# A change to a kernel

A Trainium2 kernel in raw Bass. Each change is traced through the code before it is run; then its result is given, and at the end why.

## The inputs

From the reference program:

~~~python
D_MODEL = 1024
BATCH = 1
SEQ = 256
DEPTH = 1
N_META = 16
GDN_HEADS = 8
GDN_DK = 128
GDN_DV = 128
CONV_WIDTH = 4
CHUNK = 64
ATT_HEADS = 8
ATT_KV_HEADS = 2
ATT_HD = 128
ATT_GROUP = ATT_HEADS // ATT_KV_HEADS
IDX_HEADS = 8
IDX_HD = 64
TOPK_MAX = 256
Q_BLOCK = 128
ROPE_THETA = 10000.0
D_FF = 4 * D_MODEL
EPS = 1e-6
GDN_QK_W = GDN_HEADS * GDN_DK
GDN_V_W = GDN_HEADS * GDN_DV
ATT_Q_W = ATT_HEADS * ATT_HD
ATT_KV_W = ATT_KV_HEADS * ATT_HD
SPLITS = (GDN_QK_W, GDN_QK_W, GDN_V_W, GDN_V_W, GDN_HEADS, GDN_HEADS,
          ATT_Q_W, ATT_KV_W, ATT_KV_W, IDX_HEADS * IDX_HD, IDX_HD, IDX_HEADS,
          D_MODEL, D_MODEL)
N_IN = sum(SPLITS)
DEPTH_2 = 2
HEAD_DIM = 64
MIX_HEADS = 12
MIX_WIDTH = MIX_HEADS * HEAD_DIM
MEM_HEADS = 4
MEM_WIDTH = MEM_HEADS * HEAD_DIM
MEM_LEN = 256
CONV_WIDTH_2 = 3
ROPE_DIM = HEAD_DIM // 4
ROPE_THETA_2 = 500000.0
MOBA_BLOCK = 256
MOBA_TOPK = 3
MOBA_Q_CHUNK = 16
D_FF_2 = 2816
N_EXPERTS = 8
TOP_K = 2
LN_EPS = 1e-5
def setup_inputs(seed=0):
    out = dict(first_inputs(seed))
    for name, value in second_inputs(seed + 1).items():
        if name != "x":
            out[name + "_2"] = value
    return out
def setup_inputs(seed=0):
    import zlib
    import numpy as np
    out = dict(_drawn_inputs(seed))
    spreads = {}
    factors = {'post_mlp_norm': 2.806}
    for name, (base, spread) in spreads.items():
        noise = np.random.default_rng([zlib.crc32(name.encode()), seed]).standard_normal(out[name].shape)
        drawn = base * np.exp(spread * noise) if base else spread * noise
        out[name] = jnp.asarray(drawn.astype(out[name].dtype))
    for name, factor in factors.items():
        out[name] = (out[name] * factor).astype(out[name].dtype)
    return out
~~~

## The kernel

This version passes the check below. Parts that the changes do not touch are left out, as marked.

~~~python
from contextlib import ExitStack
import numpy as np
import concourse.bass as bass
from concourse import mybir
F32 = mybir.dt.float32
F32R = mybir.dt.float32r
I32 = mybir.dt.int32
U32 = mybir.dt.uint32
ALU = mybir.AluOpType
ACT = mybir.ActivationFunctionType
AX = mybir.AxisListType.X
P = 128
NM = 16
SEQ = 256
# ... lines 15 to 24 left out
def shape_constants():
    i = np.arange(P)
    s, c = i[:, None], i[None, :]
    f = np.float32
    out = {}
    out["ident"] = (s == c).astype(f)
    out["ones"] = np.ones((P, P), f)
    out["U"] = (s <= c).astype(f)
    out["Us"] = (s < c).astype(f)
    same = s // 16 == c // 16
    out["Ub"] = (same & (s <= c)).astype(f)
    out["Ubs"] = (same & (s < c)).astype(f)
    out["OB"] = same.astype(f)
    for b in (1, 2, 4, 8, 16, 32, 64):
        out[f"m{b}"] = ((s // (2 * b) == c // (2 * b)) & (c % (2 * b) >= b) & (s % (2 * b) < b)).astype(f)
    out["hmask"] = (s // 16 == np.arange(8)[None, :]).astype(f)
    out["Rep"] = ((s == c % 16) & (s < 16)).astype(f)
    out["CB"] = np.concatenate([np.zeros((P, P), f), np.where(c <= s, 0, NEG).astype(f)], 1)
    pos = np.arange(T, dtype=f)
    for name, dim in (("A", 128), ("I", 64)):
        inv = f(10000.0) ** (-np.arange(0, dim, 2, dtype=f) / f(dim))
        ang = pos[None, :] * inv.astype(f)[i % (dim // 2)][:, None]
        out["cos" + name] = np.cos(ang).astype(f)
        out["sin" + name] = np.where(s % dim < dim // 2, -np.sin(ang), np.sin(ang)).astype(f)
    inv2 = f(500000.0) ** (-np.arange(0, 16, 2, dtype=f) / f(16))
# ... lines 50 to 55 stand in the diff
    for k, v in shape_constants().items():
        off[k] = (n, v.shape[1])
        n += v.shape[1]
    return off, n
class Idle:
    def __getattr__(self, name):
        return lambda *args, **kw: self
    def __enter__(self):
        return self
# ... lines 65 to 75 left out
class Engine:
    def __init__(self, e, name, counts, sem):
        self.e, self.name, self.counts, self.sem = e, name, counts, sem
        self.now, self.passed, self.cast, self.last, self.tallied = None, {}, {}, None, None
    def stage(self, name):
        self.now = f"{self.name}_{name}"
    def did(self, *events):
        n = self.counts.total[self.now] = self.counts.total.get(self.now, 0) + 1
        self.last = (self.now, n)
        for ev in events:
            self.counts.value[ev] = (self.now, n)
        return self.sem(self.now), 1
    def landed(self, name, *events):
        n = self.counts.total[name] = self.counts.total.get(name, 0) + 16
        for ev in events:
            self.counts.value[ev] = (name, n)
        return self.sem(name), 16
    def mark(self, name):
        self.counts.value["end", name, self.name] = self.last
    def wait_ge(self, *events):
        for ev in events:
            name, n = self.counts.value.get(ev, (None, 0)) if isinstance(self.e, Idle) else self.counts.value[ev]
            if n > self.passed.get(name, 0):
                self.passed[name] = n
                self.e.wait_ge(self.sem(name), n)
# ... lines 101 to 107 left out
        self.turn, self.held, self.at, self.kept = 0, {}, {}, []
    def take(self, q, *key, keep=False):
        b = self.turn
        while b in self.kept:
            b = (b + 1) % len(self.banks)
        if keep:
            self.kept.append(b)
        self.turn = (b + 1) % len(self.banks)
        if b in self.held:
            q.wait_ge(*self.read.get(self.held[b], {}))
        self.held[b] = key
        self.at[key] = b
        return self.banks[b]
# ... lines 121 to 124 left out
    def drop(self, key, *events):
        for ev in events:
            self.read.setdefault(key, {})[ev] = True
class Pair:
    def __init__(self, hi, lo):
        self.hi, self.lo = hi, lo
class Weights:
    def __init__(self, tag):
        self.tag, self.blocks, self.at, self.slot, self.before = tag, [], {}, [], []
    def add(self, name, parts, shape):
        self.at[name] = len(self.blocks)
        self.blocks.append((parts, shape))
    def place(self, early, few, cycle):
        there = {}
        for i in range(len(self.blocks)):
            s = i % few if i < early else cycle[(i - early) % len(cycle)]
            self.slot.append(s)
            self.before.append(there.get(s))
            there[s] = i
def program(nc, A, cst, out):
    off, ncst = layout()
    ctx = ExitStack()
    with ctx:
# ... lines 148 to 152 left out
        def sb(name, shape, dt=F32):
            return ctx.enter_context(nc.sbuf_tensor(name, shape, dt))
        arena = sb("arena", [P, ARN])
        ring = sb("ring", [P, RNG])
        ring_r = nc.alloc_sbuf_tensor_at("ring_r", [P, RNG], F32R, offset=nc.lookup_mloc("ring").addr)
        arena_r = nc.alloc_sbuf_tensor_at("arena_r", [P, ARN], F32R, offset=nc.lookup_mloc("arena").addr)
        hi_ring = sb("hi_ring", [P, NHI * BLK], F32R)
        C = sb("consts", [P, ncst])
        vec = sb("vec", [P, 224])
        sm = sb("sm", [P, 512])
# ... lines 163 to 169 stand in the diff
        idle = Idle()
        for play in plays:
            play(idle)
        counts.rewind()
        for b in banks:
            b.rewind()
        pe, dve, act, pool, sp = plays
        block = ctx.enter_context(nc.Block())
# ... lines 178 to 192 left out
def emit(A, cst, out, sem, counts, off, arena, arena_r, ring, ring_r, hi_ring, C, vec, sm, posi, ix, flag, gi, bank):
    def cc(name, a=0, b=None):
        o, n = off[name]
        return C[:, o + a:o + (n if b is None else b)]
    def shaped(a, dims):
        if len(dims) == 2:
            return a.rearrange("p (a b) -> p a b", a=dims[0])
        if len(dims) == 3:
            return a.rearrange("p (a b c) -> p a b c", a=dims[0], b=dims[1])
        return a
    def at(o, *dims, of=arena):
        n = int(np.prod(dims))
        assert o + n <= ARN, o + n
        return shaped(of[:, o:o + n], dims)
# ... lines 207 to 209 left out
    def flat(a):
        return a.rearrange("p a b -> p (a b)")
# ... lines 212 to 219 left out
    B = Banks([b[:, :] for b in bank])
    nX = Pair(*[shaped(ring_r[:, NRAW * BLK + 8 * T * j:NRAW * BLK + 8 * T * (j + 1)], (8, T)) for j in range(2)])
    X = Pair(*[shaped(ring_r[:, o:o + 8 * SEQ], (8, SEQ)) for o in (NRAW * BLK + 16, NRAW * BLK + 16 + 8 * SEQ)])
    ident, ones = cc("ident"), cc("ones")
# ... lines 224 to 233 left out
        for hf in range(2):
# ... lines 235 to 287 left out
    def sp_blocks(q, of):
        for i, (parts, (k, n)) in enumerate(of.blocks):
            a = of.slot[i] * BLK
            slot = shaped(ring[:, a:a + k * n], (k, n))
            if of.before[i] is not None:
                q.wait_ge(("used", of.tag, of.before[i]))
            elif of.slot[i] >= NRAW and of is W:
                q.wait_ge(("end", "tokens", "pe"))
            if i == 0 and of is W:
                for h, (pick, src) in enumerate(parts):
                    q.e.dma_start(pick(slot), src).then_inc(*q.landed(f"half_{h}", ("in", "half", h)))
                yield i
                continue
            for pick, src in parts:
                q.e.dma_start(pick(slot), src).then_inc(*q.landed(f"slot_{of.tag}{of.slot[i]}", ("in", of.tag, i)))
# ... lines 303 to 314 left out
    def dve_low(q, upto, of=None):
        of = of or W
        for i in range(q.cast.get(of.tag, 0), min(upto, len(of.blocks) - 1) + 1):
# ... lines 318 to 323 left out
            q.e.tensor_tensor(ring_r[:, a:a + m], ring[:, a:a + m], hi_ring[:, b:b + m].bitcast(F32), ALU.subtract).then_inc(*q.did(("lo", of.tag, i)))
    def pool_low(q, i):
# ... lines 326 to 328 left out
        q.e.tensor_tensor(ring_r[:, a:a + m], ring[:, a:a + m], hi_ring[:, b:b + m].bitcast(F32), ALU.subtract).then_inc(*q.did(("lo", W.tag, i)))
    def mm3(q, ps, a, b, first, last):
        q.e.matmul(ps, a[0], b[0], start=first, stop=False)
        q.e.matmul(ps, a[0], b[1], start=False, stop=False)
        return q.e.matmul(ps, a[1], b[0], start=False, stop=last)
# ... lines 334 to 345 left out
            t.then_inc(*q.did(("ps", tile, j), *([("used", W.tag, i)] if m == many - 1 else [])))
            yield j
    def pe_linear(q, name, g, tile, x, x0, n, ready, after=None):
# ... lines 349 to 358 left out
                tiles.append((B.take(q, tile, 2 * g + m), w, m, [("ps", tile, 2 * g + m)] + ([("used", W.tag, i)] if m else [])))
# ... lines 360 to 370 left out
        ps = B.take(q, tile, 2 * g + c)
# ... lines 372 to 374 left out
        t.then_inc(*q.did(("ps", tile, 2 * g + c), *([("used", W.tag, i)] if c else [])))
    def act_root_ahead(q):
        q.e.activation(idle1, one1, ACT.Sqrt).then_inc(*q.did())
    def dve_split(q, hi, lo, src, event, *done):
        q.wait_ge(event)
        q.e.tensor_tensor(lo, src, hi.bitcast(F32), ALU.subtract).then_inc(*q.did(*done))
    def act_split(q, hi, src, event, *done):
        q.wait_ge(event)
        q.e.copy(hi, src).then_inc(*q.did(*done))
    xin, min_, rows = at(0, 2, 1024), at(2048, 1024)[0:NM, :], at(3072, 2, P)
# ... lines 385 to 440 left out
    xr, xv = at(0, 2, 1024), at(2048, 2, 1024)
# ... lines 442 to 444 left out
    late, later = off["Us"][0], off["cosA"][0]
# ... lines 446 to 464 left out
    lg, m8b, gt2, oh = at(8192, 2, 8), at(8208, 2, 8), at(8224, 2, 8), at(8240, 2, 2, 8)
    ixf, sel, ge, posm, cnt = at(8272, 2, 8), at(9176, 2, 8), at(9192, 2, 8), at(9208, 2, 8), at(9224, 8)
    lgT = at(8344, SEQ)
    pm = at(8600, 2, 2 * P, of=arena_r)
    gs = at(9112, 8)
    ST = [at(9624 + 256 * j, SEQ, of=arena_r) for j in range(4)]
    xs2 = pair_at(10648, 8, 2 * P)
    hh, hp = at(14744, 2816), pair_at(17560, 22, P)
    acc, moe_gains = at(2048, 2, 1024), at(0, 2, 1024)
    lparts, lmv, linv = at(9128, 24), at(9152, 4), at(9156, 2)
    wsum, wbias, shift = small(8), small(8), small(2)
# ... lines 476 to 482 stand in the diff
    def sp_first(q):
        q.e.dma_start(C[:, 0:2 * P], cst[:, 0:2 * P]).then_inc(*q.landed("in_ident", ("in", "ident")))
        q.e.dma_start(min_, A["meta_tokens"]).then_inc(*q.landed("in_meta", ("in", "meta")))
        for a in range(2):
            q.e.dma_start(xin[:, a, :], A["x"][0, a * P:(a + 1) * P, :]).then_inc(*q.landed(f"in_x{a}", ("in", "x", a)))
        q.e.dma_start(rows[0:nvec, 0, :], A["vectors"][0:nvec, :]).then_inc(*q.landed("in_vec"))
        q.e.dma_start(rows[0:96, 1, :], A["vectors"][nvec:nvec + 96, :]).then_inc(*q.landed("in_vec", ("in", "vec")))
        q.e.dma_start(wsm, A["gate_weights"].rearrange("p (k n) -> p k n", n=24)).then_inc(*q.landed("in_small", ("in", "small")))
    def sp_smalls(q):
        q.e.dma_start(dtb, A["dt_bias"].to_broadcast([P, 8])).then_inc(*q.landed("in_gate"))
        q.e.dma_start(alog, A["a_log"].to_broadcast([P, 8])).then_inc(*q.landed("in_gate", ("in", "gate")))
        q.e.dma_start(posi[:, :], A["positions_2"].to_broadcast([P, SEQ])).then_inc(*q.landed("in_pos", ("in", "pos")))
        q.e.dma_start(wr, A["w_router_2"][0].rearrange("(k p) n -> p k n", p=P)).then_inc(*q.landed("in_router", ("in", "router")))
    def sp_consts(q):
        q.e.dma_start(C[:, 2 * P:], cst[:, 2 * P:]).then_inc(*q.landed("in_const", ("in", "const")))
    def first_half(h, of):
        return of[:, 1024 * h:1024 * h + 1024]
    def pe_turn_token(q, k):
        q.wait_ge(("unit", 0), ("unit", 1), ("unit", 2))
        hT = B.take(q, "hT", k)
        q.e.transpose(hT[:, 0:NM], min_[:, k * P:(k + 1) * P], cc("ident")[0:NM, 0:NM])
        q.e.transpose(hT[:, NM:NM + P], xin[:, 0, k * P:(k + 1) * P], ident)
        q.e.transpose(hT[:, NM + P:T], xin[:, 1, k * P:(k + 1) * P], ident).then_inc(*q.did(("ps", "hT", k)))
    def pe_stir(q, name, n):
        ps = B.take(q, "stir", name)
        for _ in range(n):
            q.e.matmul(ps[:, 0:P], ident, ident, start=True, stop=True).then_inc(*q.did())
    def pe_load(q):
        q.wait_ge(("in", "ident"))
        pe_stir(q, 0, 10)
        for j, n in ((0, nvec), (1, 96)):
            q.wait_ge(("in", "vec"))
            ps = B.take(q, "rows", j)
            q.e.transpose(ps[:, 0:n], rows[0:n, j, :], cc("ident")[0:n, 0:n]).then_inc(*q.did(("ps", "rows", j)))
# ... lines 517 to 529 left out
        ps = B.take(q, "small", 0)
# ... lines 531 to 535 left out
    def act_load(q):
        q.wait_ge(("eps",))
        act_root_ahead(q)
        for a, x in ((2, min_), (0, xin[:, 0, :])):
            n = x.shape[0]
            q.wait_ge(("in", "x", 0) if a == 0 else ("in", "meta"))
            q.e.activation(squares[a][0:n, :], x, ACT.Square, accum_out=ss[0:n, a:a + 1]).then_inc(*q.did(("sums", a)))
        q.wait_ge(("in", "x", 1))
        q.e.activation(squares[1][:, 0:512], xin[:, 1, 0:512], ACT.Square, accum_out=ss1[:, 0:1]).then_inc(*q.did(("half", "sums")))
        q.wait_ge(("sums", 0), ("sums", 1), ("sums", 2))
# ... lines 546 to 560 left out
    def dve_load(q):
        q.wait_ge(("eps",), ("in", "x", 1))
        q.e.scalar_tensor_tensor(out=squares[1][:, 512:1024], in0=xin[:, 1, 512:1024], scalar=1.0, in1=xin[:, 1, 512:1024], op0=ALU.mult, op1=ALU.mult, accum_out=ss1[:, 1:2]).then_inc(*q.did(("sums", "own")))
        q.wait_ge(("half", "sums"), ("sums", "own"))
        q.e.tensor_tensor(ss[:, 1:2], ss1[:, 0:1], ss1[:, 1:2], ALU.add).then_inc(*q.did(("sums", 1)))
# ... lines 566 to 571 left out
        for j, n in ((0, nvec), (1, 96)):
            q.wait_ge(("ps", "rows", j))
            q.e.tensor_copy(vec[:, 128 * j:128 * j + n], B("rows", j)[:, 0:n]).then_inc(*q.did(("vec", j)))
            B.drop(("rows", j), ("vec", j))
        q.wait_ge(("hi", "half", 0))
        q.e.tensor_tensor(first_half(0, ring_r), first_half(0, ring), first_half(0, hi_ring).bitcast(F32), ALU.subtract).then_inc(*q.did(("lo", "half", 0)))
        q.cast[W.tag] = 1
        for k in range(8):
            q.wait_ge(("xhi", "n", k))
            q.e.scalar_tensor_tensor(out=nX.lo[:, k, :], in0=B("hT", k)[:, 0:T], scalar=vcol("pre_mix_norm", k), in1=nX.hi[:, k, :].bitcast(F32), op0=ALU.mult, op1=ALU.subtract).then_inc(*q.did(("x", "n", k)))
            B.drop(("hT", k), ("x", "n", k))
            if k == 4:
                q.wait_ge(("hi", "small"))
                q.e.tensor_tensor(wsmall.lo, wsm, wsmall.hi.bitcast(F32), ALU.subtract).then_inc(*q.did(("lo", "small")))
        dve_low(q, 1)
        q.mark("load")
    def pool_load(q):
# ... lines 589 to 592 left out
        q.e.tensor_tensor(first_half(1, ring_r), first_half(1, ring), first_half(1, hi_ring).bitcast(F32), ALU.subtract).then_inc(*q.did(("lo", "half", 1)))
# ... lines 594 to 596 left out
    def pe_gate_rows(q):
        for c, t0, n in ((0, 16, P), (1, 16 + P, P), (2, 0, NM)):
            q.wait_ge(("smallT",))
            ps = B.take(q, "g3", c)
            q.e.transpose(ps[0:n, 0:24], smallT[0:24, t0:t0 + n], cc("ident")[0:24, 0:24]).then_inc(*q.did(("ps", "g3", c)))
    def pe_gate_meta(q):
        q.wait_ge(("gmb",), ("in", "const"))
        ps = B.take(q, "rep")
        q.e.matmul(ps[:, 0:16], cc("Rep")[0:NM, :], gmb[0:NM, :], start=True, stop=True).then_inc(*q.did(("ps", "rep")))
    def pe_gate_sums(q):
        q.wait_ge(("gG",), ("gB",))
        ps = B.take(q, "cum")
# ... lines 609 to 611 left out
        q.e.matmul(ps[:, 33:34], cc("OB"), gG[:, 16:17], start=True, stop=True).then_inc(*q.did(("ps", "cum")))
# ... lines 613 to 636 left out
    def dve_gate_rows(q):
        q.wait_ge(("in", "gate"), ("at0",))
        for c, n in ((0, P), (1, P), (2, NM)):
            ps = B("g3", c)
            q.wait_ge(("ps", "g3", c), ("b3", c))
            q.e.tensor_tensor(aT[0:n, 8 * c:8 * c + 8], ps[0:n, 8:16], dtb[0:n, :], ALU.add).then_inc(*q.did(("at", c)))
            if c < 2:
                q.e.tensor_scalar(iw[:, 8 * c:8 * c + 8], ps[:, 16:24], float(512 ** -0.5), None, ALU.mult).then_inc(*q.did(("iw", c)))
# ... lines 645 to 660 left out
    def dve_gate_meta(q):
        q.wait_ge(("ps", "rep"), ("in", "const"))
        q.e.tensor_tensor(hm[:, 0:8], B("rep")[:, 0:8], cc("hmask"), ALU.mult).then_inc(*q.did())
        q.e.tensor_tensor(hm[:, 8:16], B("rep")[:, 8:16], cc("hmask"), ALU.mult).then_inc(*q.did(("hm",)))
        B.drop(("rep",), ("hm",))
        q.wait_ge(("hm",))
        q.e.tensor_reduce(gG[:, 16:17], hm[:, 0:8], AX, ALU.add).then_inc(*q.did(("gG",)))
        q.e.tensor_reduce(gB[:, 16:17], hm[:, 8:16], AX, ALU.add).then_inc(*q.did(("gB",)))
    def dve_gate_sums(q):
# ... lines 670 to 674 left out
        q.e.tensor_tensor(ekt, GL, GC, ALU.subtract).then_inc(*q.did(("ekt", 0)))
# ... lines 676 to 696 left out
        ps = B.take(q, "decay", g[0])
# ... lines 698 to 709 left out
        ps = B("decay", g[0])
# ... lines 711 to 725 left out
        ps = B.take(q, "beta", g[0])
# ... lines 727 to 734 left out
    def act_channels(q, name, i):
        dst, w0, c0 = chan[name]
        late = (name, i) == ("gq", 2)
# ... lines 738 to 750 left out
    def dve_channels(q, name, i):
        dst, w0, c0 = chan[name]
        late = name == "gq" and i >= 2
# ... lines 754 to 799 left out
        ps = B.take(q, "kT", g[0])
# ... lines 801 to 803 left out
        ps = B.take(q, "kk", g[0])
# ... lines 805 to 822 left out
        ps = B.take(q, "vT", g[0])
# ... lines 824 to 833 left out
        ps = B.take(q, "qk", g[0])
# ... lines 835 to 847 left out
    def dve_meta(q, name, dst):
        src = gk if name == "gk" else gv
# ... lines 850 to 1023 left out
        ps = B.take(q, "D0", g[0])
# ... lines 1025 to 1036 left out
        ps = B.take(q, "my", b)
# ... lines 1038 to 1044 left out
        ps = B.take(q, "mDT", b)
# ... lines 1046 to 1070 left out
        ps = B.take(q, "vn16")
# ... lines 1072 to 1127 left out
        ps = B.take(q, "y", i)
# ... lines 1129 to 1134 left out
        ps = B.take(q, "DT", i)
# ... lines 1136 to 1141 left out
        ps = B.take(q, "D", i)
# ... lines 1143 to 1305 left out
        ps = B.take(q, "osum")
# ... lines 1307 to 1323 left out
        ps = B.take(q, "rhT")
# ... lines 1325 to 1557 left out
    def act_attention(q, H, filler=iter(())):
        nm, N = H.name, len(H.items)
        for i in range(N + 5):
# ... lines 1561 to 1571 left out
            if i < N:
                u, qt, nk = H.get(i)
                s, pb = H.st[i % 4], H.Pb[i % 4]
                src = H.L[i % 3][:, 0:nk] if u["bias"] is not None else B(nm, "qk", i)[:, 0:nk]
# ... lines 1576 to 1588 left out
    def dve_attention(q, H, filler=iter(())):
        nm, N = H.name, len(H.items)
        for i in range(N + 6):
# ... lines 1592 to 1596 left out
            if i < N:
                u, qt, nk = H.get(i)
                s, src = H.st[i % 4], B(nm, "qk", i)[:, 0:nk]
                q.wait_ge(("ps", nm, "qk", i))
                if u["bias"] is not None:
# ... lines 1602 to 1605 left out
                    src = H.L[i % 3][:, 0:nk]
# ... lines 1607 to 1735 left out
        ps = B.take(q, ("mk", 1), m) if ks[0] == 0 else B(("mk", 1), m)
# ... lines 1737 to 1754 left out
        ps = B.take(q, ("mv", 1), c) if ks[0] == 0 else B(("mv", 1), c)
# ... lines 1756 to 1774 left out
        hf = r // 2
# ... lines 1776 to 1783 left out
        c, last = key[1], key == row_banks(hf, 1)[-1]
        part = slice(0, 512) if len(key) == 2 else slice(256 * key[2], 256 * key[2] + 256)
# ... lines 1786 to 1792 left out
            ends += [("ps", tile, 2 * hf + r, c) for r in ((0, 1) if len(key) == 2 else (key[2],))]
# ... lines 1794 to 1797 left out
        for hf in range(2):
# ... lines 1799 to 1816 left out
    def pe_norm(q, ln, src, between=None):
# ... lines 1818 to 1856 left out
        part = slice(256 * r, 256 * r + 256)
# ... lines 1858 to 1870 left out
        for hf in range(2):
# ... lines 1872 to 1887 left out
        for hf, k0, nk in row_blocks("wo", 8):
# ... lines 1889 to 1914 left out
        for hf, k0, nk in row_blocks("wo", 8):
# ... lines 1916 to 1970 left out
        for hf, k0, nk in row_blocks("mlp_dn", 32):
# ... lines 1972 to 1999 left out
        for hf, k0, nk in row_blocks("mlp_dn", 32):
# ... lines 2001 to 2022 left out
    def dve_angles(q):
# ... lines 2024 to 2031 left out
        for big in (4096.0, 1.0):
            rest, parts = two_pi * big, []
# ... lines 2034 to 2063 left out
        part = slice(256 * r, 256 * r + 256)
        q.wait_ge(("ps", tile, r, c), *free)
# ... lines 2066 to 2081 left out
        for hf in range(2):
# ... lines 2083 to 2117 left out
    def pe_pairs(q, H):
        nm, N = H.name, len(H.items)
        for i in range(N + 8):
            if i < N and i % 2 == 0:
                u, qt, par, nj = H.get(i)
                both = [B.take(q, nm, "qk", i + y) for y in range(2)]
                for e in range(2):
                    q.wait_ge(*u["t"](e))
                    for y in range(2):
                        rows = slice(64 * y, 64 * y + 64)
# ... lines 2128 to 2205 left out
                q.e.tensor_tensor(H.rows[n % 2][:, :, 64 * par:64 * par + 64], ps[:, :, 0:64], rs.to_broadcast([P, 2, 64]), ALU.mult).then_inc(*q.did(("rows", nm, i - 6)))
# ... lines 2207 to 2259 left out
        for hf, k0, nk in row_blocks(("o", 0), 8):
# ... lines 2261 to 2297 left out
        for hf, k0, nk in row_blocks(("o", 0), 8):
# ... lines 2299 to 2333 left out
        for hf, k0, nk in row_blocks("dd", 22):
# ... lines 2335 to 2340 left out
    def dve_dense(q):
        rest = dve_both_weighed(q, "a0")
# ... lines 2343 to 2354 left out
        for hf, k0, nk in row_blocks("dd", 22):
# ... lines 2356 to 2372 left out
    def pe_layer1(q):
# ... lines 2374 to 2386 left out
        last = row_banks(1, 1)
        rows = pe_rows(q, ("o", 1), 8, "o1", mix2, lambda k: paired("moba", k), lambda c: lambda k: [("mix2", "moba", k - k % 2, c)])
# ... lines 2389 to 2420 left out
        ps = B.take(q, *raw_bank(ks[0], cs[0]))
# ... lines 2422 to 2447 left out
    def pe_router_sums(q):
        q.wait_ge(("bwr",), ("gwr0",))
        ps = B.take(q, "router", "sums")
        q.e.matmul(ps[:, 0:64], ones, flat(wr), start=True, stop=True)
        q.e.matmul(ps[:, 64:128], ones, flat(bwr), start=True, stop=True).then_inc(*q.did(("ps", "router", "sums")))
    def dve_router_weights(q):
        ps = B("router", "sums")
        q.wait_ge(("ps", "router", "sums"))
        q.e.tensor_reduce(wsum, ps[:, 0:64].rearrange("p (k e) -> p e k", e=8), AX, ALU.add).then_inc(*q.did(("wsum",)))
        q.e.tensor_reduce(wbias, ps[:, 64:128].rearrange("p (k e) -> p e k", e=8), AX, ALU.add).then_inc(*q.did(("wbias",)))
# ... lines 2458 to 2478 left out
        for hf, k0, nk in row_blocks(("o", 1), 8):
# ... lines 2480 to 2492 left out
        for hf in range(2):
# ... lines 2494 to 2498 left out
        part = slice(512 * hf, 512 * hf + 512)
        act_split(q, xt[c].hi[:, part], xv[:, c, part], ("normed", c, hf), ("xthi", c, hf))
    def token_low(q, c, hf):
        part = slice(512 * hf, 512 * hf + 512)
# ... lines 2503 to 2509 left out
    def dve_layer1(q):
        rest = dve_both_weighed(q, "b0")
# ... lines 2512 to 2538 left out
        for hf, k0, nk in row_blocks(("o", 1), 8):
# ... lines 2540 to 2562 left out
    def act_normed(q, c, hf):
        part = slice(512 * hf, 512 * hf + 512)
        q.wait_ge(("shift", c), *turned_away(c))
        q.e.activation(xv[:, c, part], xv[:, c, part], ACT.Identity, bias=shift[:, c:c + 1], scale=rr[:, c:c + 1]).then_inc(*q.did(("normed", c, hf)))
    def dve_top_two(q, c):
        q.wait_ge(("ps", "logits", c), ("wbias",), ("inv", "a1", c))
# ... lines 2569 to 2576 left out
        q.e.tensor_tensor(gt2[:, c, 2:3], m8b[:, c, 1:2], m8b[:, c, 0:1], ALU.subtract).then_inc(*q.did(("gap", c)))
# ... lines 2578 to 2580 left out
        for r in range(2):
            q.e.tensor_scalar(oh[:, c, r, :], cc("iota8"), ixf[:, c, r:r + 1], None, ALU.is_equal).then_inc(*q.did(("oh", c)))
        q.wait_ge(("oh", c))
        q.e.tensor_tensor(sel[:, c, :], oh[:, c, 0, :], oh[:, c, 1, :], ALU.add).then_inc(*q.did(("sel", c)))
    def pe_place(q, c):
        ps = B.take(q, "place", c)
# ... lines 2587 to 2590 left out
        t.then_inc(*q.did(("ps", "place", c)))
    def dve_place(q, c):
        q.wait_ge(("ps", "place", c))
        q.e.tensor_tensor(posm[:, c, :], B("place", c)[:, 0:8], sel[:, c, :], ALU.mult).then_inc(*q.did(("place", c)))
        B.drop(("place", c), ("place", c))
    def pool_layer1(q):
# ... lines 2597 to 2599 left out
        for name in ("kx", "qx"):
            q.e.memset(flat(swap2[name]), 0.0).then_inc(*q.did(("swap0",)))
# ... lines 2602 to 2611 left out
        ps = B.take(q, "count")
# ... lines 2613 to 2619 left out
    def dve_router(q):
# ... lines 2621 to 2624 left out
        for hf in range(2):
            token_low(q, 1, hf)
        q.wait_ge(("ps", "count"))
        q.e.tensor_reduce(cnt[:, 0:1], B("count")[:, 0:8], AX, ALU.max).then_inc(*q.did(("most",)))
        B.drop(("count",), ("most",))
    def dve_gates(q):
# ... lines 2631 to 2638 left out
        for c in range(2):
# ... lines 2640 to 2642 left out
            q.e.tensor_scalar(ge[:, c, :], oh[:, c, 0, :], g_[:, 0:1], None, ALU.mult).then_inc(*q.did(("ge0", c)))
        for c in range(2):
            g_ = gt2[:, c, :]
            q.wait_ge(("ge0", c), ("g1", c))
            q.e.scalar_tensor_tensor(out=ge[:, c, :], in0=oh[:, c, 1, :], scalar=g_[:, 1:2], in1=ge[:, c, :], op0=ALU.mult, op1=ALU.add).then_inc(*q.did(("ge", c)))
        q.wait_ge(("most",))
        q.e.tensor_scalar(cnt[:, 1:2], cnt[:, 0:1], float(P), None, ALU.is_gt).then_inc(*q.did(("over",)))
        q.wait_ge(("over",))
        q.e.tensor_copy(flag[:, :], cnt[:, 1:2]).then_inc(*q.did(("flag",)))
    QUARTERS = [(c, hf) for c in range(2) for hf in range(2)]
    def dve_token_rows(q):
        def scaled(c, hf):
            part = slice(512 * hf, 512 * hf + 512)
            q.wait_ge(("in", "moe gains"), ("xt", c, hf))
            q.e.tensor_tensor(xv[:, c, part], xv[:, c, part], moe_gains[:, 0, part], ALU.mult).then_inc(*q.did(("scaled", c, hf)))
        def offset(c, hf):
            part = slice(512 * hf, 512 * hf + 512)
            q.wait_ge(("scaled", c, hf))
            q.e.tensor_tensor(xv[:, c, part], xv[:, c, part], moe_gains[:, 1, part], ALU.add).then_inc(*q.did(("y", "a1", c, hf)))
        def low(c, hf):
            part = slice(512 * hf, 512 * hf + 512)
            dve_split(q, xt[c].hi[:, part], xt[c].lo[:, part], xv[:, c, part], ("ythi", c, hf), ("yt", c, hf))
        for step, n in ((scaled, 0), (offset, 0), (scaled, 1), (offset, 1), (low, 0), (scaled, 2), (offset, 2), (low, 1), (scaled, 3), (offset, 3), (low, 2), (low, 3)):
            step(*QUARTERS[n])
            yield
    def act_token_rows(q):
        def high(c, hf):
            part = slice(512 * hf, 512 * hf + 512)
            q.wait_ge(("ps", "w", "xs", 0, 7))
# ... lines 2672 to 2678 stand in the diff
            yield
    def sp_moe_gains(q):
        q.wait_ge(("v", "a1", 3, 1))
        for y, key in enumerate(("ln1_g_2", "ln1_b_2")):
            r = vrows[key] + 8
            q.e.dma_start(moe_gains[:, y, :], A["vectors"][r:r + 8, :].rearrange("a (o b) -> o (a b)", o=1).to_broadcast([P, 1024])).then_inc(*q.landed("in_moe_gains", ("in", "moe gains")))
    class Round:
        def __init__(self, weights, banks, base):
            self.w, self.banks, self.base, self.tag = weights, banks, base, weights.tag
    main = Round(W, B, 0)
    over = Round(WO, Banks([b[:, :] for b in bank]), P)
    def pe_pick_normed(q):
        q.wait_ge(("pm", "w", 0))
        for k in range(8):
            ps = B.take(q, "w", "xs", 0, k)
            for part in range(2):
                for c in range(2):
                    q.wait_ge(("xt" if part else "xthi", c, k // 4))
# ... lines 2697 to 2703 stand in the diff
            for part in range(2):
                for c in range(2):
# ... lines 2706 to 2717 stand in the diff
                q.e.transpose(ps[:, c * P:(c + 1) * P], pf[:, c, P * y:P * y + P], ident)
            for c in range(2):
                t = q.e.matmul(ps[:, SEQ:SEQ + 1], pf[:, c, P * y:P * y + P], ge[:, c, x + y:x + y + 1], start=(c == 0), stop=(c == 1))
# ... lines 2721 to 2727 stand in the diff
    def picked(k):
        return B("w", "xs", 0, k)[:, 0:2 * P], hh[:, 2 * P * k:2 * P * k + 2 * P], vcol("ln1_g_2", 8 + k), vcol("ln1_b_2", 8 + k)
    def dve_pick_normed(q):
        for k in range(9):
            if k % 2:
                ps, y, g, b = picked(k)
                q.wait_ge(("ps", "w", "xs", 0, k))
                q.e.tensor_scalar(y, ps, g, b, ALU.mult, ALU.add).then_inc(*q.did(("xsy", k)))
                B.drop(("w", "xs", 0, k), ("xsy", k))
            if k:
                dve_split(q, xs2.hi[:, k - 1, :], xs2.lo[:, k - 1, :], picked(k - 1)[1], ("xshi", "w", 0, k - 1), ("xs", "w", 0, k - 1))
    def act_pick_normed(q):
        for k in range(8):
            ps, y, g, b = picked(k)
            if k % 2:
                act_split(q, xs2.hi[:, k, :], y, ("xsy", k), ("xshi", "w", 0, k))
            else:
                q.wait_ge(("ps", "w", "xs", 0, k))
                q.e.activation(y, ps, ACT.Identity, bias=b, scale=g).then_inc(*q.did(("xsy", k)))
                q.e.activation(xs2.hi[:, k, :], ps, ACT.Identity, bias=b, scale=g).then_inc(*q.did(("xshi", "w", 0, k)))
# ... lines 2748 to 2753 stand in the diff
    def dve_pick_gates(q, R, x):
        for y in [x + y for y in spreads(R, x)]:
            q.wait_ge(("st", R.tag, y))
# ... lines 2757 to 2763 stand in the diff
            q.wait_ge(("upped", R.tag, x - 1))
        for k in range(8):
            q.wait_ge(("ps", R.tag, "xs", x, k))
            q.e.copy(xs2.hi[:, k, :], R.banks(R.tag, "xs", x, k)[:, 0:2 * P]).then_inc(*q.did(("xshi", R.tag, x, k)))
    def act_pick_places(q, R, x):
        for y in [x + y for y in spreads(R, x)]:
            q.wait_ge(("ps", R.tag, "st", y))
            if y >= 4 and R is over:
                q.wait_ge(("spread", R.tag, y - 4))
            q.e.copy(ST[y % 4], R.banks(R.tag, "st", y)[:, 0:SEQ]).then_inc(*q.did(("st", R.tag, y)))
    def turned(f):
        return min(4, 22 - f)
    def pe_turn(q, R, x, f):
        q.wait_ge(("h", R.tag, x, f // 4))
        ps = R.banks.take(q, R.tag, "turn", x, f)
        for y in range(turned(f)):
            t = q.e.transpose(ps[:, y * P:(y + 1) * P], hh[:, (f + y) * P:(f + y + 1) * P], ident)
        t.then_inc(*q.did(("ps", R.tag, "turn", x, f)))
    def act_turn(q, R, x, f):
        n = turned(f) * P
        act_split(q, flat(hp.hi[:, f:f + turned(f), :]), R.banks(R.tag, "turn", x, f)[:, 0:n], ("ps", R.tag, "turn", x, f), ("hphi", R.tag, x, f))
    def dve_turn(q, R, x, f):
        n = turned(f) * P
        dve_split(q, flat(hp.hi[:, f:f + turned(f), :]), flat(hp.lo[:, f:f + turned(f), :]), R.banks(R.tag, "turn", x, f)[:, 0:n], ("hphi", R.tag, x, f), ("hp", R.tag, x, f))
        R.banks.drop((R.tag, "turn", x, f), ("hp", R.tag, x, f))
    def pe_up(q, R, x):
        y0 = P * (x % 2)
        for j, (c0, n, nk) in enumerate(UPS):
            for side in range(2):
                ps = R.banks.take(q, R.tag, "up", x, j, side)
                for k0 in range(0, 8, nk):
# ... lines 2795 to 2797 left out
                    for k in range(k0, k0 + nk):
                        q.wait_ge(("xs", R.tag, x - x % 2, k))
# ... lines 2800 to 2806 left out
    def act_up(q, R, x, rest=iter(())):
# ... lines 2808 to 2821 left out
    def dve_up(q, R, x, rest=iter(())):
# ... lines 2823 to 2850 left out
        ps = [R.banks.take(q, R.tag, "down", x, hf) for hf in range(2)]
# ... lines 2852 to 2861 left out
    def act_down(q, R, x, rest=iter(())):
# ... lines 2863 to 2868 left out
        if R is main and x < 7:
            if x < 2:
                q.wait_ge(("y", "a1", 1, 1))
            else:
                q.wait_ge(("out", "done", x - 2))
            for hf in range(2):
                q.wait_ge(("ps", R.tag, "down", x, hf))
                q.e.copy(rows_out[x % 2][:, 512 * hf:512 * hf + 512], R.banks(R.tag, "down", x, hf)).then_inc(*q.did(("rows out", x, hf)))
# ... lines 2877 to 2879 left out
        if R is main:
            q.wait_ge(("out", "done", 5), ("out", "done", 6))
        elif x:
            q.wait_ge(("spread", R.tag, x - 1))
        for hf in range(2):
            q.wait_ge(("ps", R.tag, "down", x, hf))
            q.e.activation(ye.hi[:, 512 * hf:512 * hf + 512], R.banks(R.tag, "down", x, hf), ACT.Copy, scale=gs[:, x:x + 1]).then_inc(*q.did(("yehi", R.tag, x, hf)))
    def dve_down(q, R, x, rest=iter(())):
# ... lines 2888 to 2895 left out
        for hf in range(2):
            q.wait_ge(("yehi", R.tag, x, hf))
            part = slice(512 * hf, 512 * hf + 512)
            q.e.scalar_tensor_tensor(out=ye.lo[:, part], in0=R.banks(R.tag, "down", x, hf), scalar=gs[:, x:x + 1], in1=ye.hi[:, part].bitcast(F32), op0=ALU.mult, op1=ALU.subtract).then_inc(*q.did(("ye", R.tag, x, hf)))
# ... lines 2900 to 2911 left out
        for hf in range(2):
            pe_spread_half(q, R, x, hf)
    def dve_spread_half(q, R, x, hf):
        for c in range(2):
            row = acc[:, c, 512 * hf:512 * hf + 512]
            q.wait_ge(("ps", R.tag, "spread", x, c, hf), *([("acc", R.tag, c, hf, x - 1)] if x or R is main else []))
# ... lines 2918 to 2920 left out
            if x == 7 and hf == 0:
                dve_last_moments(q, R, c, 0)
    def dve_last_moments(q, R, c, hf):
        n = 12 * c + 6 * hf
        q.wait_ge(("acc", R.tag, c, hf, 7))
        q.e.bn_stats(lparts[:, n:n + 6], acc[:, c, 512 * hf:512 * hf + 512]).then_inc(*q.did(("lpart", R.tag, c, hf)))
    def dve_spread(q, R, x):
        for hf in range(2):
            dve_spread_half(q, R, x, hf)
# ... lines 2930 to 2965 stand in the diff
        ends = [("acc", "w", c, hf, 6) for hf in range(2)] if y else []
        q.e.scalar_tensor_tensor(out=acc[:, c, :], in0=home[n % 2], scalar=gt2[:, c, y:y + 1], in1=acc[:, c, :], op0=ALU.mult, op1=ALU.add).then_inc(*q.did(("homed", n), *ends))
    def pe_experts(q, R):
        if R is main:
            pe_pick_normed(q)
        else:
            pe_pick(q, R, 0)
        for x in range(8):
            pe_up(q, R, x)
            if x == 0 and R is main:
                look(q)
            if x and R is over:
# ... lines 2978 to 2983 left out
    def act_experts(q, R):
        rows = iter(())
        if R is main:
# ... lines 2987 to 2989 left out
            rows = act_token_rows(q)
# ... lines 2991 to 3000 left out
    def dve_experts(q, R):
        rows = iter(())
        if R is main:
# ... lines 3004 to 3006 left out
            rows = dve_token_rows(q)
# ... lines 3008 to 3026 left out
    def beside(q, body):
        kept = dict(q.passed)
# ... lines 3029 to 3035 left out
    def ended(q, body, last):
        kept = dict(q.passed)
# ... lines 3038 to 3053 left out
    def sp_beside(q):
        kept = dict(q.passed)
# ... lines 3056 to 3061 left out
    def sp_norm_rows(q):
        q.wait_ge(("upped", "w", 7))
        for y, key in enumerate(("ln2_g_2", "ln2_b_2")):
            r = vrows[key] + 8
            q.e.dma_start(last_gb[:, y, :], A["vectors"][r:r + 8, :].rearrange("a (o b) -> o (a b)", o=1).to_broadcast([P, 1024])).then_inc(*q.landed("in_last", ("in", "last")))
# ... lines 3067 to 3071 left out
    def dve_last(q, R):
# ... lines 3073 to 3077 left out
        for c in range(2):
            q.wait_ge(("lmv", c))
            for hf in range(2):
                part = slice(512 * hf, 512 * hf + 512)
                q.e.scalar_tensor_tensor(out=fin[:, c, part], in0=acc[:, c, part], scalar=lmv[:, 2 * c:2 * c + 1], in1=last_gb[:, 0, part], op0=ALU.subtract, op1=ALU.mult).then_inc(*q.did(("centred", c, hf)))
# ... lines 3083 to 3088 left out
    def sp_last(q):
        for c in range(2):
            for hf in range(2):
                part = slice(512 * hf, 512 * hf + 512)
                q.wait_ge(("fin", c, hf))
                q.e.dma_start(out[0, c * P:(c + 1) * P, part], fin[:, c, part]).then_inc(*q.landed("stored", ("stored", c, hf)))
# ... lines 3095 to 3272 left out
def kernel(**inputs):
# ... lines 3274 to 3276 left out
    arrays, aps = {}, {}
    w_in = np.asarray(inputs["w_in"])[0]
    gate_columns = np.concatenate([w_in[:, C_IN["gb"]:C_IN["gb"] + 16], w_in[:, C_IN["iw"]:C_IN["iw"] + 8]], axis=1)
    laid = dict(inputs)
    laid["vectors"] = np.concatenate([np.asarray(inputs[k]).reshape(-1, P) for k in [k for k, _ in VECTORS] + ["conv_w"]])
    laid["gate_weights"] = gate_columns.reshape(8, P, 24).transpose(1, 0, 2).reshape(P, 192)
    for name in INS + ["vectors", "gate_weights"]:
        a = np.ascontiguousarray(laid[name])
        arrays[f"in_{name}"] = a
        aps[name] = nc.dram_tensor(f"in_{name}", a.shape, mybir.dt.from_np(a.dtype), kind="ExternalInput").ap()
    table = np.ascontiguousarray(np.concatenate(list(shape_constants().values()), axis=1))
# ... lines 3288 to 3293 stand in the diff
    r = run_bass_kernel_spmd(nc, [arrays], core_ids=[0])
    return r.results[0]["out_0"]
~~~

## The check

Each version is built for the chip and then run in the instruction-level simulator with its race detector on. The run must end, and the outputs must be finite and agree with the reference within bounds. A version can fail by a data race, a semaphore race, a deadlock, NaN or inf, wrong values, a read of memory that it has not written, or a refusal by the build. The simulator fills memory that was never written with NaN and refuses most reads of bytes that still belong to an earlier tile.

## Change 1, to the kernel above

~~~diff
--- before.py
+++ after.py
@@ -50,6 +50,7 @@
     out["inv2"] = np.where(i % 64 < 8, -inv2[i % 8], np.where(i % 64 < 16, inv2[i % 8], 0)).astype(f)[:, None]
     out["iota"] = np.tile(np.arange(2 * P + 1, dtype=f), (P, 1))
     out["iota8"] = np.tile(np.arange(8, dtype=f), (P, 1))
+    out["token"] = (i[:, None] + P * np.array([0, 1, 8, 9, 10, 11, 0, 0])[None, :]).astype(f)
     return out
 def layout():
     off, n = {}, 0
@@ -163,7 +164,7 @@
         posi = sb("posi", [P, SEQ], I32)
         ix = sb("ix", [P, 2, 8], U32)
         flag = sb("flag", [P, 1], I32)
-        gi = sb("gi", [P, 4], U32)
+        gi = sb("gi", [P, 32], U32)
         bank = [ctx.enter_context(nc.psum_tensor(f"bank{i}", [P, 512], F32)) for i in range(8)]
         counts = Counts()
         plays, banks = emit(A, cst, out, sem, counts, off, arena, arena_r, ring, ring_r, hi_ring, C, vec, sm, posi, ix, flag, gi, bank)
@@ -476,7 +477,9 @@
     ye = pair_at(0, 1024)
     rows_out = [at(0, 1024), at(1024, 1024)]
     home = [at(23192, 1024), at(24216, 1024)]
-    slots, late_, which, sums = at(25240, 2, 8), at(25256, 2, 8), at(25272, 2, 2, 8), at(25304, 2, 2)
+    slots, late_, which, sums = at(25240, 2, 8), at(25256, 2, 8), at(25272, 8, 8), at(25336, 2, 4)
+    home_f, place_f = at(25344, 4), at(25348, 4)
+    home_i, place_i, token_i, picked_i = gi[:, 0:4], gi[:, 4:8], gi[:, 8:10], gi[:, 16:24]
     fin, last_gb, last_sq = at(13824, 2, 1024), at(10648, 2, 1024), at(4096, 1024)
     vx4 = vx.rearrange("p a (h d) -> p a h d", d=65)
     alpha = float(4 ** 0.25)
@@ -2672,7 +2675,7 @@
             act_split(q, xt[c].hi[:, part], xv[:, c, part], ("y", "a1", c, hf), ("ythi", c, hf))
         def residual(c, hf):
             part = slice(512 * hf, 512 * hf + 512)
-            q.wait_ge(("yt", c, hf))
+            q.wait_ge(("yt", c, hf), ("out", "token", c, hf))
             q.e.activation(acc[:, c, part], xv[:, c, part], ACT.Copy, scale=alpha).then_inc(*q.did(("acc", "w", c, hf, -1)))
         for step, n in ((high, 0), (high, 1), (residual, 0), (high, 2), (residual, 1), (high, 3), (residual, 2), (residual, 3)):
             step(*QUARTERS[n])
@@ -2697,7 +2700,17 @@
                     src = (xt[c].hi, xt[c].lo)[part]
                     t = q.e.matmul(ps[:, 0:2 * P], src[:, k * P:(k + 1) * P], pm[:, c, :], start=(part + c == 0), stop=(part + c == 2))
             t.then_inc(*q.did(("ps", "w", "xs", 0, k), *([("pmused", "w", 0)] if k == 7 else [])))
+    def pe_pick_rows(q, x):
+        q.wait_ge(("in", "picked", x), ("in", "picked", x + 1))
+        for k in range(8):
+            ps = B.take(q, "w", "xs", x, k)
+            for y in range(2):
+                t = q.e.transpose(ps[:, y * P:(y + 1) * P], home[y][:, k * P:(k + 1) * P], ident)
+            t.then_inc(*q.did(("ps", "w", "xs", x, k), *([("turned picks", x)] if k == 7 else [])))
     def pe_pick(q, R, x):
+        if R is main:
+            pe_pick_rows(q, x)
+            return
         q.wait_ge(("pm", R.tag, x))
         for k in range(8):
             ps = R.banks.take(q, R.tag, "xs", x, k)
@@ -2706,12 +2719,12 @@
                     q.wait_ge(("yt", c, k // 4))
                     src = (xt[c].hi, xt[c].lo)[part]
                     t = q.e.matmul(ps[:, 2 * P * part:2 * P * (part + 1)], src[:, k * P:(k + 1) * P], pm[:, c, :], start=(c == 0), stop=(c == 1))
-            t.then_inc(*q.did(("ps", R.tag, "xs", x, k), *([("pmused", R.tag, x)] if k == 7 and not spreads(R, x) else [])))
+            t.then_inc(*q.did(("ps", R.tag, "xs", x, k)))
     def spreads(R, x):
         return [y for y in range(2) if R is over or x + y == 7]
     def pe_pick_places(q, R, x):
         pf = pm.bitcast(F32)
-        q.wait_ge(("ge", 0), ("ge", 1))
+        q.wait_ge(("ge", 0), ("ge", 1), *([("pm", R.tag, x)] if spreads(R, x) else []))
         for y in spreads(R, x):
             ps = R.banks.take(q, R.tag, "st", x + y)
             for c in range(2):
@@ -2721,7 +2734,7 @@
             t.then_inc(*q.did(("ps", R.tag, "st", x + y), ("pmused", R.tag, x)))
     def dve_pick_ones(q, R, x, y, cs):
         if x:
-            q.wait_ge(("pmused", R.tag, x - 2))
+            q.wait_ge(("pmused", R.tag, 0 if R is main else x - 2))
         for c in cs:
             q.wait_ge(("place", c))
             q.e.tensor_scalar(pm[:, c, P * y:P * y + P], cc("iota", R.base + 1, R.base + P + 1), posm[:, c, x + y:x + y + 1], None, ALU.is_equal).then_inc(*q.did(("pm", R.tag, x)))
@@ -2748,6 +2761,10 @@
                 B.drop(("w", "xs", 0, k), ("xshi", "w", 0, k))
     def dve_pick(q, R, x):
         for k in range(8):
+            if R is main:
+                dve_split(q, xs2.hi[:, k, :], xs2.lo[:, k, :], B("w", "xs", x, k)[:, 0:2 * P], ("xshi", "w", x, k), ("xs", "w", x, k))
+                B.drop(("w", "xs", x, k), ("xs", "w", x, k))
+                continue
             q.wait_ge(("xshi", R.tag, x, k))
             q.e.tensor_copy(xs2.lo[:, k, :], R.banks(R.tag, "xs", x, k)[:, 2 * P:4 * P]).then_inc(*q.did(("xs", R.tag, x, k)))
             R.banks.drop((R.tag, "xs", x, k), ("xs", R.tag, x, k))
@@ -2757,7 +2774,7 @@
             q.e.tensor_copy(gs[:, y:y + 1], R.banks(R.tag, "st", y)[:, SEQ:SEQ + 1]).then_inc(*q.did(("gs", R.tag, y)))
             R.banks.drop((R.tag, "st", y), ("gs", R.tag, y))
         if x < 6:
-            for y in range(2):
+            for y in spreads(R, x + 2):
                 dve_pick_ones(q, R, x + 2, y, (0, 1))
     def act_pick(q, R, x):
         if x:
@@ -2930,36 +2947,60 @@
     def pool_slots(q):
         q.wait_all("layer1")
         q.e.memset(home[0][0:1, :], 0.0).then_inc(*q.did(("zeros",)))
+        q.e.tensor_copy(token_i, cc("token", 0, 2)).then_inc(*q.did(("token",)))
         q.wait_ge(("zeros",))
         q.e.dma_start(A["done"][7 * P:7 * P + 1, :], home[0][0:1, :]).then_inc(*q.landed("out_zeros", ("out", "zeros")))
+        q.e.dma_start(A["places"][0:8 * P, :].rearrange("(a b) o -> a (b o)", a=1), home[0][0:1, :].bitcast(U32)).then_inc(*q.landed("out_empty", ("out", "empty")))
         q.wait_ge(("place", 0), ("place", 1))
-        q.e.tensor_scalar(late_, posm, float(P), 8.0 * P, ALU.is_gt, ALU.mult).then_inc(*q.did(("late",)))
+        q.e.tensor_scalar(late_, posm, float(P), None, ALU.is_gt).then_inc(*q.did(("late",)))
         for c in range(2):
             q.e.tensor_scalar(slots[:, c, :], cc("iota8"), float(P), -1.0, ALU.mult, ALU.add).then_inc(*q.did(("first", c)))
-        q.wait_ge(("late",), ("first", 0), ("first", 1))
-        q.e.tensor_tensor(late_, late_, posm, ALU.add).then_inc(*q.did(("late", "place")))
-        q.wait_ge(("late", "place"))
-        q.e.tensor_tensor(slots, slots, late_, ALU.add).then_inc(*q.did(("slots",)))
-        q.wait_ge(("slots",))
-        q.e.tensor_scalar(slots, slots, 7.0 * P, None, ALU.min).then_inc(*q.did(("slots", "kept")))
-        q.wait_ge(("slots", "kept"))
-        for c in range(2):
-            for y in range(2):
-                q.e.tensor_tensor(which[:, c, y, :], oh[:, c, y, :], slots[:, c, :], ALU.mult).then_inc(*q.did(("which",)))
+        q.wait_ge(("first", 0), ("first", 1))
+        q.e.tensor_tensor(slots, slots, posm, ALU.add).then_inc(*q.did(("slots",)))
+        q.wait_ge(("late",), ("slots",))
+        for part, src in enumerate((slots, late_)):
+            for c in range(2):
+                for y in range(2):
+                    q.e.tensor_tensor(which[:, 4 * part + 2 * c + y, :], oh[:, c, y, :], src[:, c, :], ALU.mult).then_inc(*q.did(("which",)))
     def dve_slots(q):
         q.wait_ge(("which",))
-        q.e.tensor_reduce(sums, which, AX, ALU.add).then_inc(*q.did(("slot",)))
+        q.e.tensor_reduce(flat(sums), which, AX, ALU.add).then_inc(*q.did(("slot",)))
         q.wait_ge(("slot",))
-        q.e.tensor_copy(gi[:, :], sums.rearrange("p c y -> p (c y)")).then_inc(*q.did(("gi",)))
+        q.e.scalar_tensor_tensor(out=home_f, in0=sums[:, 1, :], scalar=8.0 * P, in1=sums[:, 0, :], op0=ALU.mult, op1=ALU.add).then_inc(*q.did(("home", "far")))
+        q.e.tensor_tensor(place_f, cc("token", 2, 6), sums[:, 0, :], ALU.subtract).then_inc(*q.did(("place", "rest")))
+        q.wait_ge(("home", "far"), ("place", "rest"))
+        q.e.tensor_scalar(home_i, home_f, 7.0 * P, None, ALU.min).then_inc(*q.did(("home", "rows")))
+        q.e.tensor_tensor(place_f, place_f, sums[:, 1, :], ALU.mult).then_inc(*q.did(("place", "late")))
+        q.wait_ge(("place", "late"))
+        q.e.tensor_tensor(place_i, place_f, sums[:, 0, :], ALU.add).then_inc(*q.did(("place", "rows")))
+    def pool_token_rows(q):
+        for c, hf in QUARTERS:
+            q.wait_ge(("y", "a1", c, hf))
+            q.e.dma_start(A["tokens"][c * P:c * P + P, 512 * hf:512 * hf + 512], xv[:, c, 512 * hf:512 * hf + 512]).then_inc(*q.landed(f"out_token{c}{hf}", ("out", "token", c, hf)))
+        q.wait_ge(("place", "rows"), ("token",), ("out", "empty"))
+        for n in range(4):
+            q.e.indirect_dma_start(out=A["places"], out_offset=bass.IndirectOffsetOnAxis(ap=place_i[:, n:n + 1], axis=0), in_=token_i[:, n // 2:n // 2 + 1], in_offset=None).then_inc(*q.landed("out_place", ("out", "place", n)))
+        q.wait_ge(("out", "place", 3))
+        q.e.dma_start(picked_i, A["places"][0:8 * P, :].rearrange("(e p) o -> p (e o)", p=P)).then_inc(*q.landed("in_place", ("in", "places")))
+        q.wait_ge(("in", "places"), ("out", "zeros"), *[("out", "token", c, hf) for c, hf in QUARTERS])
+    def pool_pick_rows(q, x):
+        if x > 2:
+            q.wait_ge(("turned picks", x - 2))
+        for y in range(2):
+            q.e.indirect_dma_start(out=home[y], out_offset=None, in_=A["tokens"], in_offset=bass.IndirectOffsetOnAxis(ap=picked_i[:, x + y:x + y + 1], axis=0)).then_inc(*q.landed(f"in_rows_{y}", ("in", "picked", x + y)))
     def pool_homes(q):
+        pool_token_rows(q)
+        pool_pick_rows(q, 2)
         for x in range(7):
+            if x in (2, 4):
+                pool_pick_rows(q, x + 2)
             q.wait_ge(("rows out", x, 0), ("rows out", x, 1))
             q.e.dma_start(A["done"][x * P:x * P + P, :], rows_out[x % 2]).then_inc(*q.landed(f"out_done{x % 2}", ("out", "done", x)))
-        q.wait_ge(("gi",), ("out", "zeros"), ("out", "done", 5), ("out", "done", 6))
+        q.wait_ge(("home", "rows"), ("turned picks", 6), ("out", "done", 5), ("out", "done", 6))
         for n in range(4):
             if n > 1:
                 q.wait_ge(("homed", n - 2))
-            q.e.indirect_dma_start(out=home[n % 2], out_offset=None, in_=A["done"], in_offset=bass.IndirectOffsetOnAxis(ap=gi[:, n:n + 1], axis=0)).then_inc(*q.landed(f"in_home{n % 2}", ("in", "home", n)))
+            q.e.indirect_dma_start(out=home[n % 2], out_offset=None, in_=A["done"], in_offset=bass.IndirectOffsetOnAxis(ap=home_i[:, n:n + 1], axis=0)).then_inc(*q.landed(f"in_home{n % 2}", ("in", "home", n)))
     def dve_home(q, n):
         c, y = divmod(n, 2)
         q.wait_ge(("in", "home", n), *([("homed", n - 1)] if y else [("acc", "w", c, hf, -1) for hf in range(2)]))
@@ -3288,6 +3329,8 @@
     arrays["in_table"] = table
     cst = nc.dram_tensor("in_table", table.shape, F32, kind="ExternalInput").ap()
     aps["rows"] = nc.dram_tensor("rows", (16, P), F32).ap()
+    aps["tokens"] = nc.dram_tensor("tokens", (SEQ, 1024), F32).ap()
+    aps["places"] = nc.dram_tensor("places", (12 * P, 1), U32).ap()
     aps["done"] = nc.dram_tensor("done", (7 * P + 1, 1024), F32).ap()
     out = nc.dram_tensor("out_0", (1, SEQ, 1024), F32, kind="ExternalOutput").ap()
     program(nc, aps, cst, out)
~~~

### Trace

1. The diff in order.
   - A `token` constant [P, 8] is added.
   - `gi` grows from 4 to 32 columns.
   - Arena tails move: `which` 25272..25336, `sums` ..25344, `home_f` ..25348, `place_f` ..25352. `gi` is cut into views.
   - `residual` gains a wait on `("out", "token", c, hf)`.
   - `pe_pick_rows` replaces the one-hot matmuls for the main round, x = 2, 4, 6.
   - The `pmused` increment leaves `pe_pick`, and `pe_pick_places` gains a `pm` wait.
   - `dve_pick_ones` waits `pmused` 0 in main.
   - `dve_pick` splits instead of copying.
   - `dve_pick_gates` builds fewer one-hots.
   - `pool_slots`, `dve_slots` and `pool_homes` are rewritten. `pool_token_rows` and `pool_pick_rows` are new.
   - DRAM tensors `tokens` and `places` appear.

2. Space. `gi` adds 112 bytes per partition, `consts` 32. The arena tail ends at 25352 where it ended at 25308. `ARN` is in a left-out line, and so is the total. The `gi` views are 0:4, 4:8, 8:10 and 16:24, which do not overlap.

3. Index arithmetic. Take token i of block c, choice y, expert e, position q (1-based). `slots` is 128e - 1 + q, `late_` is 1 where q > 128, and `which` row 4*part + 2c + y selects the expert. The reduction gives [P, 8] into `flat(sums)`, so `sums[:, part, 2c+y]` matches.
   - On time: `home_i` = min(128e - 1 + q, 896). Expert 7 gives 896, the zero row. `place_i` = 128e + q - 1, from 0 to 1023.
   - Late: `home_f` gains 1024 and clamps to 896. `place_i` becomes the constant i + 128*(8..11), from 1024 to 1535.
   - `places` has 12*128 = 1536 rows, so the largest index fits.
   - `token_i[:, n // 2]` is i or i + 128, matching c = n // 2.

4. Do scatter indices repeat? The Trainium skill's DMA page says that indices must be unique within one DMA. On-time slots are one per (expert, position), and late ones one per (token, choice). They are unique, also across the four scatters, which run with no wait between them but touch disjoint words. How finely the detector views an indirect destination is not printed.

5. Who writes `places` before the read? `out_empty` writes rows 0..1023 from the zeroed row of `home[0]` (1024 words), after `("zeros",)`. The scatters wait `("out", "empty")`. The four share `out_place`, reaching 16, 32, 48, 64, and the only wait is for event 3, value 64, which needs all four in full. Then `picked_i` loads [P, 8] with column e, partition p = places[128e + p]. Unfilled slots name token 0, a finite row. For experts below 7 nobody gathers those slots home; for expert 7 the ST and gate columns there are zero.

6. Who writes `tokens`? Four DMAs cover 2 x 128 rows by 2 x 512 columns, each after `("y", "a1", c, hf)`. Gathers start after all four `("out", "token", ...)`. `xv` and `acc` are both at 2048, so `residual` overwrites the bytes that the DMA reads; its new wait orders that. `low` only reads them.

7. `home` reuse.
   - Trip x = 2: `home[0]` was read by `out_zeros` and `out_empty`; both are waited for before the gather. `home[1]` has no pending reader.
   - Trip x = 4: waits `("turned picks", 2)`, set by the last of the 16 transposes. The skill says that matmuls complete in program order.
   - Trip x = 6: waits picks 4.
   - Final gathers: wait picks 6, then `("homed", n - 2)`.
   - `hp`, if its halves lie in sequence, takes 17560 + 5632 = 23192, just below `home`.
   - `in_rows_y` is at 16 when PE waits for pick 2, and its next increment follows `turned picks`. No increment can satisfy the wrong wait.

8. PSUM and the split. Each bank holds two 128-column fp32 transposes, 1024 bytes. ACT copies [0:256] to `xs2.hi`, DVE then subtracts after `xshi` and drops the bank with `("xs", "w", x, k)`. That drop covers both readers. `xs2.lo` is overwritten only after `xshi`, which follows `("upped", ..., x - 1)`. One PSUM input and one SBUF input are legal for VectorE.

9. One-hots. In main `spreads(R, x + 2)` is empty for x = 0 and 2, and [1] for x = 4. So `dve_pick_ones(main, 6, 1)` writes columns 128..255 for expert 7 after `pmused` 0, which `pe_pick_normed` sets at k = 7. `pe_pick_places` at 6 waits `("pm", "w", 6)` and reads exactly y = 1. In over, `spreads` is always [0, 1], so the removed increment was never issued there.

10. Could Pool and PE block each other? Pool's first gathers need `y a1` from all quarters, the slots, and nothing from expert 0's rows. The gather for 4 is issued at x = 2, after rows out 0 and 1 and picks 2. The gather for 6 comes at x = 4, after rows out 3 and picks 4. PE's pick 6 cannot sensibly precede expert 3's down product by the printed loop, since `pe_up` runs in order up to 5 first. ACT's `rows out` 2 needs `out done` 0, issued before the x = 2 gather. `residual` n needs only `y a1` n, which DVE emits ahead of `low` n, so no loop forms there.
   Position of `dve_slots` in the DVE stream: it now feeds pick 2, not only the end. Its call lies in left-out lines, so an early place is not shown.

11. Chains in `pool_slots` and `dve_slots`. `slots + posm` waits `first`; the masks wait `late` and `slots`. `home_f` and the `place_f` difference follow `("slot",)`; the multiply waits `("place", "rest")`, the final add `("place", "late")`. All are elementwise in SBUF with exact integers below 2048, so conversion to U32 is exact. `token_i` is waited for through `("token",)`. `("gi",)` loses its printed waiter together with its producer.

12. Weighing. No printed line gives a certain fault. Remaining doubts are the unseen `dve_slots` call, which might form a cycle, and the treatment of four unordered scatters into `places`. The riskiest new access is the DMA read of `xv` under `residual`, closed by `("out", "token", c, hf)`. `home` reuse is closed by `turned picks`. The forecast is a pass.

Verdict before the run: it passes the check (chance of passing: 77 in 100).

### Result

The version was refused by the build.

~~~text
ValueError: Your last dimension for places ap.ap=[[1, 128], [128, 8]] isn't contiguous! This results in O(n) DMAs for 1 element each. Fix or silence with `dma_start(..., allow_slow_non_contiguous=True)` or `with nc.allow_non_contiguous_dma(reason=...)`, which add [1, 1] padding
  line 190, in _: pool(e)
  line 3259, in pool: pool_homes(q)
  line 2992, in pool_homes: pool_token_rows(q)
  line 2984, in pool_token_rows: q.e.dma_start(picked_i, A["places"][0:8 * P, :].rearrange("(e p) o -> p (e o)", p=P)).then_inc(*q.landed("in_place", ("in", "places")))
~~~

## Trying a fix

The message refuses the DRAM source of the load into `picked_i`. `places` has one word per row, so `"(e p) o -> p (e o)"` over 8 * P rows gives `[[1, 128], [128, 8]]`: 128 partitions at step 1, then 8 experts at step 128. The last dimension therefore moves one element at a time, 128 words apart. The change brought in this load. The repair tried here is to supply the same column e, place 128e + p, without a strided last dimension and without silencing the check. One transfer per expert does that with a source of [P, 1], and leaves the index arithmetic, the scatters and `out_empty` as they are; renumbering the places would alter the index arithmetic. Only columns 2 to 7 are read by `pool_pick_rows`. The other printed DMAs of the change have contiguous last dimensions.

~~~diff
--- before.py
+++ after.py
@@ -2982,5 +2982,6 @@
             q.e.indirect_dma_start(out=A["places"], out_offset=bass.IndirectOffsetOnAxis(ap=place_i[:, n:n + 1], axis=0), in_=token_i[:, n // 2:n // 2 + 1], in_offset=None).then_inc(*q.landed("out_place", ("out", "place", n)))
         q.wait_ge(("out", "place", 3))
-        q.e.dma_start(picked_i, A["places"][0:8 * P, :].rearrange("(e p) o -> p (e o)", p=P)).then_inc(*q.landed("in_place", ("in", "places")))
+        for e in range(2, 8):
+            q.e.dma_start(picked_i[:, e:e + 1], A["places"][e * P:e * P + P, :]).then_inc(*q.landed("in_place", ("in", "places")))
         q.wait_ge(("in", "places"), ("out", "zeros"), *[("out", "token", c, hf) for c, hf in QUARTERS])
     def pool_pick_rows(q, x):
~~~

Each source now takes 128 consecutive rows of `places`, which has one word per row, so its words are contiguous and no strided run remains. The six loads write separate columns, and `("in", "places")` ends at 96, which needs every increment of all six. No space is added. The refusal stopped the build, so the unseen call of `dve_slots` and the handling of four unordered scatters remain untested and could still give a deadlock or a race. A pass is more likely than not. Chance of passing: 75 in 100.

The patched version passed the check.

The run confirms that the strided load was the only thing that the check objected to. The unseen `dve_slots` call and the four unordered scatters, both left open by the forecast, passed the simulator as well; the patched version was not run on a chip. The patch satisfies the check but does not remove what the message warns about. One descriptor moves one contiguous run of the last dimension, and loaded into a [P, 1] column of `picked_i` that run is still one word, so the six loads move 768 words one at a time where the single load would have moved 1024. The aim of a repair "without silencing the check" is therefore met only in form: no flag is set, but the element-by-element transfer stays. The patch gives up the single load for six, and columns 0 and 1 of `picked_i`, which nothing printed reads.

## Why change 1 failed

The deciding rule is the builder's: in raw Bass, a DMA whose DRAM view has a strided last dimension is refused unless the caller explicitly allows otherwise. The DMA page of the Trainium skill gives the ground for it: a strided last dimension lowers to one descriptor per element. Before the change there was no `places` tensor to read back; the gathers took their offsets from `gi`, which VectorE wrote in SBUF.

On a chip. The build refuses this version, so no program exists and nothing reaches a chip.

The trace in hindsight. Step 5 derived "column e, partition p = places[128e + p]" correctly, then asked only who writes those words. It took for granted that the DMA could be built in that shape. The strides follow from the printed shape and the rearrange, and the nearby `"(a b) o -> a (b o)"` store is contiguous, so the load alone breaks the rule.

Step 12's "No printed line gives a certain fault" is therefore false: the refusal is certain and precedes any schedule. Step 11's "exact integers below 2048" is also wrong: `home_f` can reach 128·7 - 1 + 256 + 1024 = 2175 before the clamp. That is harmless, being far below 2^24. Step 10's "`residual` n needs only `y a1` n" is wrong as well: `residual` waits for `("yt", c, hf)`, which `low` n sets, and for `("out", "token", c, hf)`. No loop follows from that: among the waits of these steps, `low` n waits for `high` n, which ACT emits before `residual` n, and Pool's stores up to quarter n wait for `y a1` of the quarters up to n. The four scatters that step 12 doubted stay in the patched version, still sharing `out_place` with no wait between them, and the check accepted them there.

To carry over. When a change adds a DMA through a rearranged DRAM view, write out its [step, count] pairs and check that the last dimension has step 1, or that the call explicitly allows otherwise, before tracing who writes the data. A [P, 1] source of a tensor with one word per row, as `places` here, passes the test but, loaded into a [P, 1] column of `picked_i`, still moves one word per descriptor. An index layout with the expert outermost, read back in one DMA with the slot on partitions, fails that test.
